# A change to a kernel

A Trainium2 kernel in raw Bass. Each change is traced through the code before it is run; then its result is given, and at the end why.

## The inputs

From the reference program:

~~~python
D_MODEL = 1024
BATCH = 1
SEQ = 256
DEPTH = 1
MEM_LEN = 256
EPS = 1e-6
S5_WIDTH = 512
S5_GROUP = 16
S5_GROUPS = S5_WIDTH // S5_GROUP
S5_STATE = 64
SGU_WIDTH = 1024
SGU_HEADS = 8
SGU_HEAD_DIM = SGU_WIDTH // SGU_HEADS
CHUNK = 128
XATTN_HEADS = 4
XATTN_HEAD_DIM = D_MODEL // XATTN_HEADS
D_FF = ((8 * D_MODEL // 3 + 255) // 256) * 256
OFF_U = S5_WIDTH
OFF_V = OFF_U + SGU_WIDTH
OFF_GA = OFF_V + SGU_WIDTH
OFF_GB = OFF_GA + D_MODEL
IN_COLS = OFF_GB + D_MODEL
DEPTH_2 = 2
HEAD_DIM = 64
NA_HEADS = 8
NA_WIDTH = NA_HEADS * HEAD_DIM
GRID_W = 64
NA_KH_MAX = 8
NA_KW = 16
NA_QCOLS = 16
NA_KCOLS = NA_QCOLS + NA_KW
SW_HEADS = 8
SW_KV_HEADS = 2
SW_GROUP = SW_HEADS // SW_KV_HEADS
SW_WIDTH = SW_HEADS * HEAD_DIM
SW_KV_WIDTH = SW_KV_HEADS * HEAD_DIM
SW_WINDOW = 128
SW_BLOCK = 128
ROT_DIM = HEAD_DIM // 4
ROPE_THETA = 500000.0
OFF_QNA = NA_WIDTH
OFF_KNA = 2 * NA_WIDTH
OFF_VNA = 3 * NA_WIDTH
OFF_QSW = OFF_VNA + SW_WIDTH
OFF_KSW = OFF_QSW + SW_KV_WIDTH
def setup_inputs(seed=0):
    out = dict(first_inputs(seed))
    for name, value in second_inputs(seed + 1).items():
        if name != "x":
            out[name + "_2"] = value
    return out
def setup_inputs(seed=0):
    import zlib
    import numpy as np
    out = dict(_drawn_inputs(seed))
    spreads = {}
    factors = {'mix_norm_g': 4.813,
     's5_lam_re': 64.0,
     's5_lam_im': 25.248,
     's5_log_step': 28.939,
     's5_b_re': 40.496,
     's5_b_im': 40.928,
     's5_c_re': 40.96,
     's5_c_im': 40.208,
     'sgu_ln_g': 8.0,
     'sgu_ln_b': 8.0,
     'sgu_bias': 7.67,
     'xattn_norm_g': 8.0,
     'mem_norm_g': 8.0,
     'ffn_norm_g': 4.039,
     'final_norm_g': 2.759,
     'emb_ln_g_2': 2.87,
     'emb_ln_b_2': 2.811,
     'b_gate_2': 8.0,
     'na_rpb_2': 8.0,
     'sw_sink_2': 8.0,
     'w_branch_na_2': 3.361,
     'w_branch_sw_2': 4.879,
     'w_out_2': 2.759}
    for name, (base, spread) in spreads.items():
        noise = np.random.default_rng([zlib.crc32(name.encode()), seed]).standard_normal(out[name].shape)
        drawn = base * np.exp(spread * noise) if base else spread * noise
        out[name] = __import__('jax').numpy.asarray(drawn.astype(out[name].dtype))
    for name, factor in factors.items():
        out[name] = (out[name] * factor).astype(out[name].dtype)
    return out
~~~

## The kernel

This version passes the check below. Parts that the changes do not touch are left out, as marked.

~~~python
from contextlib import ExitStack
import numpy as np
import concourse.bass as bass
from concourse import mybir
P = 128
TOK = 256
TB = TOK // P
D = 1024
KD = D // P
SLOTS = 7
CHUNK_F = 2048
BANKS = 8
# ... lines 13 to 28 left out
MOE_CHUNKS = 3 * MOE_PER
# ... lines 30 to 33 left out
PAIR_N = 8
# ... lines 35 to 41 left out
def ffn_order(steps):
    out = [("gate", 0), ("up", 0)]
    for s in range(1, steps):
        out += [("gate", s), ("up", s), ("down", s - 1)]
    return out + [("down", steps - 1)]
FF_ORDER = ffn_order(FF_STEPS)
def ffn_chunks(name):
    return [("k2" if part == "down" else "k8", f"{name}_{part}", s) for part, s in FF_ORDER]
def moe_chunks(e):
    out = []
    for part, step in moe_order():
        kind, name = ("k2", "moe_down") if part == "down" else ("k8", "moe_" + part)
        out.append((kind, name, e * MOE_PER + step))
    return out
def moe_order():
    out = []
    for s in range(MOE_PER):
        out += [("gate", s), ("up", s)]
        if s >= 2:
            out.append(("down", s - 2))
    return out + [("down", MOE_PER - 2), ("down", MOE_PER - 1)]
MOE_ORDER = moe_order()
MOE_N = {c: n for n, c in enumerate(MOE_ORDER)}
MOE_FREED = [n + 2 if part == "gate" else n + 1 for n, (part, s) in enumerate(MOE_ORDER)]
# ... lines 66 to 69 left out
def plan_chunks():
# ... lines 71 to 76 left out
    for layer in range(2):
        c += [("k8", f"w_in_{layer}", i) for i in range(17)]
# ... lines 79 to 85 left out
def split_plan():
    out = [((("k8", "w_" + n, i)), (n, i)) for n in ("out", "q", "xo") for i in range(4)]
    for m in range(2):
        units = [(f"projb{m}", i) for i in range(5)] + [(f"{n}{m}", i) for n in ("qk", "ga") for i in range(4)]
        units += [(f"gb{m}", 2 * i + 1) for i in range(4)]
        out += [(("k8", f"w_in_{m}", i), unit) for i, unit in enumerate(units)]
# ... lines 92 to 95 left out
def plan_units():
# ... lines 97 to 104 left out
    u.append(("xa", 1))
    u += [("bu", i) for i in range(8)] + [("zu", 0)] + [("bu", i) for i in range(8, BLK // 2)]
    add("kmat", 1)
    u += [("zu", i) for i in range(1, 4)]
    add("ga", 4)
    add("gb", 4)
    add("k", 4)
    add("v", 4)
    add("sgu", 4)
    add("y", 4)
    add("pb", 3)
    add("glu", 2)
    u.append(("pb", 3))
    add("pa", 4)
    turned_units(u, "out", "t_xattn")
    u += [("q", 0), ("t_xattn", 3)]
    u += [("q", i) for i in range(1, 4)]
    attention_units(u, "x", 4)
    turned_units(u, "xo", "t_ffn")
    u.append(("t_ffn", 3))
    for m in range(2):
        u += [(f"t_in{m}", 0), (f"t_in{m}", 1), (f"projb{m}", 0), (f"projb{m}", 1), (f"t_in{m}", 2), (f"t_in{m}", 3)]
        u += [(f"projb{m}", i) for i in range(2, 5)]
# ... lines 128 to 134 stand in the diff
        add(f"last{m}", TB)
        add(f"t_mid{m}", 4)
    add("router", 1)
    add("pos", 1)
    return u
def turned_units(u, name, turned):
    for i in range(4):
        u.append((name, i))
        if i >= 1:
            u.append((turned, i - 1))
def attention_units(u, name, heads, gate=None):
    for i in range(-1, heads + 2):
        if i + 1 < heads:
            u.append((name + "_s", i + 1))
        if 0 <= i - 1 < heads:
            u.append((name + "_t", i - 1))
        if 0 <= i - 2 < heads:
            u.append((name + "_o", i - 2))
# ... lines 153 to 159 stand in the diff
            u += [(name + "_t", 2 * j - 2), (name + "_t", 2 * j - 1)]
        if 0 <= j < PAIR_N:
            u.append((gate, j))
        if j == PAIR_N:
            u += [(after, 0), (after, 1)]
        if j >= 1:
            u.append((name + "_o", j - 1))
    u += [(after, 2), (after, 3)]
CHUNKS = plan_chunks()
CHUNK_AT = {c: n for n, c in enumerate(CHUNKS)}
UNITS = plan_units()
SPLIT = split_plan()
SPLIT_AT = {c: n for n, (c, _) in enumerate(SPLIT)}
BORROWED = {SPLIT_AT[("k8", f"w_in_{m}", 2)]: (m + 1) * FF_STEPS for m in range(2)}
assert FF_ORDER.index(("up", FF_STEPS - 1)) % SPLITS == 0
WP_EARLY = (FF_ORDER.index(("gate", FF_STEPS - 2)), FF_ORDER.index(("down", FF_STEPS - 3)),
            FF_ORDER.index(("down", FF_STEPS - 2)))
XF_USES = ["out", "t_xattn", "x_o", "t_ffn", "t_in0", "out0", "t_mid0", "t_in1", "out1"]
UNIT_AT = {u: n for n, u in enumerate(UNITS)}
MOE_C0 = CHUNK_AT[("k8", "moe_gate", 0)]
assert len(CHUNKS) % SLOTS == 0 and MOE_C0 % SLOTS == 0 and MOE_CHUNKS % SLOTS == 0
assert len(CHUNK_AT) == len(CHUNKS) and len(UNIT_AT) == len(UNITS)
def build(nc, a, out):
    with ExitStack() as ctx:
        def sb(name, shape, dt=F32):
            return ctx.enter_context(nc.sbuf_tensor(name, shape, dt))
        def sem(name):
            return ctx.enter_context(nc.semaphore(name))
# ... lines 188 to 219 left out
        with ExitStack() as early:
            def region(name, shape, dt=F32):
                return early.enter_context(nc.sbuf_tensor(name, shape, dt))
# ... lines 223 to 233 left out
        with ExitStack() as dense:
            def operand(name, shape):
                return dense.enter_context(nc.sbuf_tensor(name, shape, F32R))
# ... lines 237 to 239 left out
            dense.enter_context(nc.sbuf_tensor("constants_stay_1", [P, 8192], F32))
# ... lines 241 to 302 left out
        before = big[:, 15968:16096]
# ... lines 304 to 414 left out
        def moe_parts(n, high, low):
# ... lines 416 to 420 left out
            at = (n - half) % SLOTS
            both = ring[:, at:at + 2, :] if at + 1 < SLOTS else ring[:, ::-at, :]
# ... lines 423 to 426 left out
        passes = [("x", 4), ("at0", PAIR_N), ("at1", PAIR_N)]
# ... lines 428 to 434 left out
        def sink_col(m, i):
            head = i // 2 + 4 * (i % 2)
            return sink[:, m, head:head + 1]
        block = ctx.enter_context(nc.Block())
        @block.sync
        def _(sp):
# ... lines 441 to 475 left out
        def _(pool):
# ... lines 477 to 485 left out
            def norm_load(m, which, used):
                pool.wait_ge(xn_ready, used)
                for n in range(2):
                    at = 3 + 4 * m + 2 * which + n
                    pool.dma_start(bc[:, 2 * which + n, :], a["bc"][at:at + 1, :].to_broadcast([P, D])
# ... lines 491 to 500 left out
        def _(pe):
# ... lines 502 to 564 left out
            def split_a(unit, chunk, tiles=(0, 1), x_h=xf_h, x_l=xf_l):
                if 0 in tiles:
                    open_unit(pe, unit)
                wh, wl = split_chunk(chunk)
                for j in tiles:
                    for k in range(KD):
                        for i, (w, x) in enumerate(((wh, x_h), (wh, x_l), (wl, x_h))):
                            last = nc.tensor.matmul(bank(unit)[:, j * TOK:(j + 1) * TOK], w[:, k, j * P:(j + 1) * P],
                                                    x[:, k, :], start=(k == i == 0), stop=(k == KD - 1 and i == 2))
                            if i == j == k == 0:
                                release(last, chunk)
                if 1 in tiles:
                    close_unit(last, unit)
# ... lines 578 to 587 left out
            def split_b_block(unit, chunk, b, at, x_h=xf_h, x_l=xf_l, turned=None):
                wh, wl = split_chunk(chunk)
                for k in range(KD):
                    if turned is not None and k % 4 == 0:
                        evacuated(pe, (turned, 2 * b + k // 4))
                    for i, (x, w) in enumerate(((x_h, wh), (x_h, wl), (x_l, wh))):
                        last = nc.tensor.matmul(bank(unit)[:, at * 256:(at + 1) * 256],
# ... lines 595 to 613 left out
            def turned_b(name, turned, x_h, x_l):
                for i in range(1 if name == "out" else 0, 4):
                    open_unit(pe, (name, i))
                    for b in range(TB):
                        last = split_b_block((name, i), ("k8", "w_" + name, i), b, b, x_h, x_l)
                        if b == 0 and i >= 1:
                            turn((turned, i - 1), name)
                    close_unit(last, (name, i))
            def first_a(out, w_parts, x_h, x_l, turned, added, used):
                wh, wl = w_parts
                for ks in (range(0, 6), range(6, KD)):
                    if ks[0] == 6:
                        evacuated(pe, (turned, 3))
                    for j in range(2):
# ... lines 628 to 634 left out
                        if ks[0] == 0 and j == 0:
                            turn((turned, 3), added)
# ... lines 637 to 652 left out
            def attention(name, heads, kd, q_of, k_of, v_of, dblocks):
                g0 = head0[name]
                for i in range(-1, heads + 2):
                    if i + 1 < heads:
                        u = (name + "_s", i + 1)
                        open_unit(pe, u)
                        for b in range(TB):
                            for k in range(kd):
                                last = nc.tensor.matmul(bank(u)[:, b * 256:(b + 1) * 256],
                                                        q_of(i + 1, k)[:, b * P:(b + 1) * P], k_of(i + 1, k),
                                                        start=(k == 0), stop=(k == kd - 1))
                        close_unit(last, u)
                    if 0 <= i - 1 < heads:
                        u = (name + "_t", i - 1)
                        g = g0 + i - 1
                        pe.wait_ge(prob_ready, g + 1)
                        open_unit(pe, u)
                        for m in range(TB):
                            for b in range(TB):
                                last = nc.tensor.transpose(
                                    bank(u)[:, (2 * m + b) * P:(2 * m + b + 1) * P],
                                    prob[:, g % 2, b, m * P:(m + 1) * P], ident[:, :])
                        close_unit(last, u)
                    if 0 <= i - 2 < heads:
                        u = (name + "_o", i - 2)
                        g = g0 + i - 2
                        evacuated(pe, (name + "_t", i - 2))
                        open_unit(pe, u)
                        for j in range(dblocks):
                            for m in range(TB):
                                last = nc.tensor.matmul(bank(u)[:, j * TOK:(j + 1) * TOK],
# ... lines 684 to 692 stand in the diff
                            evacuated(pe, turned)
                        for i in heads:
                            open_unit(pe, (name + "_s", i))
                        for b in range(TB):
                            for i in heads:
                                last = nc.tensor.matmul(bank((name + "_s", i))[:, b * 256:(b + 1) * 256],
                                                        q_of(i)[:, b * P:(b + 1) * P], k_of(i),
                                                        start=True, stop=True)
                                if b == TB - 1:
                                    close_unit(last, (name + "_s", i))
                    if j >= 1:
                        g = g0 + j - 1
                        pe.wait_ge(prob_ready, g + 1)
                        for hd in range(2):
                            u = (name + "_t", 2 * j - 2 + hd)
                            open_unit(pe, u)
                            for m in range(TB):
                                for b in range(TB):
                                    last = nc.tensor.transpose(
                                        bank(u)[:, (2 * m + b) * P:(2 * m + b + 1) * P],
                                        att[(j - 1) % 2][:, 2 * hd + b, m * P:(m + 1) * P], ident[:, :])
                            close_unit(last, u)
                    if 0 <= j < PAIR_N:
                        gate_half(j)
                    if j == PAIR_N:
                        early()
                    if j >= 1:
                        u = (name + "_o", j - 1)
                        evacuated(pe, (name + "_t", 2 * j - 2))
                        evacuated(pe, (name + "_t", 2 * j - 1))
                        open_unit(pe, u)
                        for m in range(TB):
                            for hd in range(2):
                                last = nc.tensor.matmul(bank(u)[64 * hd:64 * hd + 64, 0:TOK],
                                                        v_of(2 * j - 2 + hd, m), probT[:, hd, m, :],
                                                        start=(m == 0), stop=(m == TB - 1))
                        close_unit(last, u)
# ... lines 730 to 773 left out
            def ffn(name, next_unit, raw=False):
# ... lines 775 to 777 left out
                for n, (part, s) in enumerate(FF_ORDER):
# ... lines 779 to 787 left out
                    if part == "gate" and s >= 2:
# ... lines 789 to 795 left out
                    else:
                        half_step(name, n, 2 * (s % 2) + (part == "up"), g_full if part == "gate" else u_full)
# ... lines 798 to 852 left out
            for i in range(4):
                form_a(("ga", i), ("k8", "w_in", 10 + i), xT)
# ... lines 855 to 874 left out
            for q in range(4):
# ... lines 876 to 883 left out
                for odd in range(2):
                    for r in range(2):
                        for i in range(4):
                            fwd, bwd = 4 * q + i, PAIRS + 4 * q + i
                            same, at = (fwd, states[:, :, r, fwd]) if odd else (bwd, states[:, ::-1, r, bwd])
                            nc.tensor.matmul(out[i][odd], cw[:, r, same, :], at, start=False, stop=False,
# ... lines 890 to 916 left out
            for i in range(1, 4):
                split_a(("q", i), ("k8", "w_q", i), x_h=xq_h, x_l=xq_l)
# ... lines 919 to 926 left out
            for m in range(2):
                for b in range(TB):
                    pe.wait_ge(acc_free, 2 * m + b + 1)
                    pe.wait_ge(xn_ready, 1 + 4 * m + b)
                    block_transposes(f"t_in{m}", h, b)
                    for i in range(2):
                        if b == 0:
                            open_unit(pe, (f"projb{m}", i))
                        last = split_b_block((f"projb{m}", i), ("k8", f"w_in_{m}", i), b, b,
                                             turned=f"t_in{m}" if i == 0 else None)
                        if b == TB - 1:
                            close_unit(last, (f"projb{m}", i))
                for i in range(2, 5):
                    split_b((f"projb{m}", i), ("k8", f"w_in_{m}", i))
                for i in range(4):
                    split_a((f"qk{m}", i), ("k8", f"w_in_{m}", 5 + i))
                for i in range(3):
                    split_a((f"ga{m}", i), ("k8", f"w_in_{m}", 9 + i))
                pe.wait_ge(qk_roped, m + 1)
                for u in range(3):
                    open_unit(pe, (f"t_sw{m}", u))
                    for j in range(2 if u < 2 else 1):
                        for b in range(TB):
                            last = nc.tensor.transpose(
# ... lines 951 to 957 stand in the diff
                    evacuated(pe, (f"at{m}_o", 3))
                    form_a4(f"bna{m}", ("k4", f"w_na_{m}", 0), onT, 0)
                evacuated(pe, (f"qk{m}", 3))
                pair_attention(f"at{m}",
                               lambda i: (qnT if i < 8 else qsT)[64 * (i % 2):64 * (i % 2) + 64, i % 8 // 2, :],
                               lambda i: (knT[64 * (i % 2):64 * (i % 2) + 64, i // 2, :] if i < 8 else
# ... lines 964 to 970 stand in the diff
                    form_a4(f"bsw{m}", ("k4", f"w_sw_{m}", c), osT, 2 * c)
                first_b((f"out{m}", 0), ("k8", f"w_out_{m}", 0), 4 * (m + 1))
                for i in range(1, 3):
                    split_b((f"out{m}", i), ("k8", f"w_out_{m}", i))
                for b in range(TB):
                    open_unit(pe, (f"last{m}", b))
                    close_unit(split_b_block((f"last{m}", b), ("k8", f"w_out_{m}", 3), b, 0), (f"last{m}", b))
                if m == 0:
                    for b in range(TB):
                        pe.wait_ge(xn_ready, 3 + b)
                        block_transposes("t_mid0", h, b)
                    evacuated(pe, ("t_mid0", 3))
                    ffn("dense", UNIT_AT[("t_in1", 0)])
            pe.wait_ge(loads["consts"], 80)
            open_unit(pe, ("router", 0))
            for b in range(TB):
                pe.wait_ge(xn_ready, 7 + b)
                block_transposes("t_mid1", h, b)
                evacuated(pe, ("t_mid1", 2 * b + 1))
                for k in range(KD):
                    last = nc.tensor.matmul(bank(("router", 0))[:, b * 8:(b + 1) * 8], xT[:, k, b * P:(b + 1) * P],
                                            wr[:, k, :], start=(k == 0), stop=(k == KD - 1))
# ... lines 993 to 1029 left out
            def half_product(p, half, s):
                wh, wl = split_pair(p, ("gate", "up")[half], s, 4)
# ... lines 1032 to 1109 left out
        def _(act):
# ... lines 1111 to 1142 left out
                    free_unit(last, (u0, u))
            def out_of(u, dst, func):
                take_unit(act, u)
                free_unit(nc.scalar.activation(dst, halves(bank(u)), func), u)
            def attention(name, heads, dst_of):
                g0 = head0[name]
                for i in range(heads + 2):
                    if i < heads:
                        g = g0 + i
                        act.wait_ge(negm_ready, g + 1)
                        for b in range(TB):
                            last = nc.scalar.activation(prob[:, g % 2, b, :],
                                                        bank((name + "_s", i))[:, b * 256:(b + 1) * 256], ACT.Exp,
                                                        bias=negm[:, g % 2, b:b + 1], scale=q_scale[:, 0, b:b + 1],
                                                        accum_out=ssum[:, g % 2, b:b + 1])
                        last.then_inc(exp_ready, 1)
                    if 0 <= i - 1 < heads:
                        u, g = (name + "_t", i - 1), g0 + i - 1
                        take_unit(act, u)
                        last = nc.scalar.activation(probT[:, g % 2, :, :], halves(bank(u)), ACT.Copy)
                        free_unit(last, u)
                    if 0 <= i - 2 < heads:
# ... lines 1165 to 1171 stand in the diff
                        for hd in range(2):
                            u = (name + "_t", 2 * j - 2 + hd)
                            take_unit(act, u)
                            last = nc.scalar.activation(probT[:, hd, :, :], halves(bank(u)), ACT.Copy)
                            free_unit(last, u)
                    if j + 1 < PAIR_N:
                        i = j + 1
                        act.wait_ge(negm_ready, g0 + i + 1)
                        for hd in range(2):
                            if sink_of(2 * i + hd) is not None:
                                nc.scalar.activation(esink[:, i % 2, 2 * hd:2 * hd + 2],
                                                     negm[:, i % 2, 2 * hd:2 * hd + 2], ACT.Exp,
                                                     bias=sink_of(2 * i + hd))
                        for n in range(2 * TB):
                            last = nc.scalar.activation(att[i % 2][:, n, :], att[i % 2][:, n, :], ACT.Exp,
# ... lines 1187 to 1192 stand in the diff
                        u = (name + "_o", j - 1)
                        take_unit(act, u)
                        free_unit(nc.scalar.activation(dst_of(j - 1), bank(u)[:, 0:TOK], ACT.Copy, scale=0.5), u)
                    if 0 <= j < PAIR_N and j % 2 == 1:
                        wp_part()
            def wf_part(name, n):
                at = CHUNK_AT[ffn_chunks(name)[n]]
                act.wait_ge(slot_full[at % SLOTS], 16 * (at // SLOTS + 1))
                if n >= SPLITS:
                    act.wait_ge(chunk_used, at - SPLITS + 1)
                nc.scalar.activation(wf_h[:, n % SPLITS, :], ring[:, at % SLOTS, :], ACT.Copy).then_inc(wf_high, 1)
            def high_part(p, n):
                gate = MOE_ORDER[n % MOE_CHUNKS][0] == "gate"
                for c in ((n, n + 1) if gate else (n,)):
                    act.wait_ge(slot_full[c % SLOTS], p * (16 * MOE_CHUNKS // SLOTS)
                                + 16 * (MOE_C0 // SLOTS + c // SLOTS + 1))
                src, high, _ = moe_parts(n, w_h, w_l)
                nc.scalar.activation(high, src, ACT.Copy).then_inc(w_high, 1)
            parts = [0]
            def wp_part():
                n = parts[0]
                parts[0] += 1
                at = CHUNK_AT[SPLIT[n][0]]
                act.wait_ge(slot_full[at % SLOTS], 16 * (at // SLOTS + 1))
                if n in BORROWED:
                    act.wait_ge(u_full, BORROWED[n])
                elif n >= 2:
                    take_unit(act, SPLIT[n - 2][1])
                nc.scalar.activation(wp_slot(n)[0], ring[:, at % SLOTS, :], ACT.Copy).then_inc(wp_high, 1)
# ... lines 1222 to 1237 left out
            def ffn(name, raw=False):
                f0 = ff0[name]
                for n, (part, s) in enumerate(FF_ORDER):
                    if part == "gate":
# ... lines 1242 to 1252 left out
                    if n in WP_EARLY:
                        wp_part()
# ... lines 1255 to 1320 left out
            for i in range(4):
                out_of(("ga", i), gaT[:, 2 * i:2 * i + 2, :], ACT.Sigmoid)
# ... lines 1323 to 1336 left out
            for _ in range(2):
                wp_part()
            merged_high(0)
            for u in range(3):
                wp_part()
                copy_turned(("t_xattn", u), xq_h, 2)
            wp_part()
            load_sqrt()
            copy_turned(("t_xattn", 3), xq_h, 2)
            for i in range(4):
                if i < 3:
                    wp_part()
# ... lines 1349 to 1352 left out
            wp_part()
            wf_part("ffn", 0)
            for u in range(2):
                wp_part()
# ... lines 1357 to 1368 left out
            for m in range(2):
# ... lines 1370 to 1376 left out
                for i in range(2):
                    if i == 1:
                        wp_part()
                    out_of((f"projb{m}", i), v_na[:, :, i * 256:(i + 1) * 256], ACT.Copy)
                for i in range(2):
                    wp_part()
                    out_of((f"projb{m}", 2 + i), qk_t[:, :, i * 256:(i + 1) * 256], ACT.Copy)
                u = (f"projb{m}", 4)
                wp_part()
# ... lines 1386 to 1389 left out
                for i in range(2):
                    wp_part()
                    u = (f"qk{m}", i)
                    take_unit(act, u)
                    free_unit(nc.scalar.activation(qnT[:, 2 * i:2 * i + 2, :], halves(bank(u)), ACT.Copy,
                                                   scale=HSCALE), u)
                for i in range(2):
                    wp_part()
                    out_of((f"qk{m}", 2 + i), knT[:, 2 * i:2 * i + 2, :], ACT.Copy)
                def gate(i):
                    take_unit(act, (f"ga{m}", i))
                    for j in range(2):
                        k = 2 * i + j
                        last = nc.scalar.activation(gaT[:, k, :], bank((f"ga{m}", i))[:, j * TOK:(j + 1) * TOK],
                                                    ACT.Tanh, bias=bgate[:, m, k:k + 1], scale=0.5)
                    free_unit(last, (f"ga{m}", i))
                for i in range(3):
                    wp_part()
                    gate(i)
                for u in range(3):
                    take_unit(act, (f"t_sw{m}", u))
                    if u < 2:
                        last = nc.scalar.activation(qsT[:, 2 * u:2 * u + 2, :], halves(bank((f"t_sw{m}", u))), ACT.Copy,
                                                    scale=HSCALE)
# ... lines 1414 to 1428 stand in the diff
                load_sqrt()
                if m == 0:
                    for n in range(SPLITS - 1):
                        wf_part("dense", n)
                    for b in range(TB):
                        std_block(b)
                        copy_xf_block("t_mid0", b)
                    wf_part("dense", SPLITS - 1)
                    ffn("dense")
                else:
                    for b in range(TB):
                        std_block(b)
                        copy_T_block("t_mid1", xT, b)
            for n in range(AHEAD):
                high_part(0, n)
            act.wait_ge(rexp_in, 1)
            nc.scalar.activation(rt[:, 8, :, 0], rt[:, 7, :, 0], ACT.Exp).then_inc(rexp_out, 1)
            f0 = ff0["moe"]
            def move_xe(n):
                act.wait_ge(gathered, n)
                nc.scalar.activation(xe_h[:, :, :].rearrange("p (b k) m -> p b (k m)", b=2), psum[:, 6:8, :],
                                     ACT.Copy).then_inc(xe_high, 1)
# ... lines 1451 to 1463 left out
            def one_expert(p, first):
                for n in range(-1, MOE_CHUNKS):
                    part, s = MOE_ORDER[n] if n >= 0 else ("", 0)
                    if (part, s) == ("gate", 0) and not first:
# ... lines 1468 to 1495 left out
        def _(dve):
# ... lines 1497 to 1565 left out
            def attention(name, heads):
                g0 = head0[name]
                for i in range(heads + 2):
                    if i < heads:
                        g = g0 + i
                        u = (name + "_s", i)
# ... lines 1572 to 1575 left out
                    if 0 <= i - 1 < heads:
# ... lines 1577 to 1579 left out
                        for b in range(TB):
                            last = V.tensor_scalar(prob[:, g % 2, b, :], prob[:, g % 2, b, :],
                                                   rsum[:, g % 2, b:b + 1], None, ALU.mult)
                            if b == 0:
                                free_unit(last, (name + "_s", i - 1))
# ... lines 1585 to 1587 left out
            def pair_attention(name, bias_of, sink_of):
                g0 = head0[name]
                for i in range(PAIR_N):
                    at = att[i % 2]
                    if i >= 2:
                        take_unit(dve, (name + "_t", 2 * i - 3))
                    for hd in range(2):
                        u = (name + "_s", 2 * i + hd)
                        least = sink_of(2 * i + hd)
                        take_unit(dve, u)
                        for b in range(TB):
                            n = 2 * hd + b
                            last = V.tensor_tensor_reduce(at[:, n, :], bank(u)[:, b * 256:(b + 1) * 256],
                                                          bias_of(2 * i + hd)[:, b, :], 1.0,
                                                          -3.0e38 if least is None else least, ALU.add, ALU.max,
                                                          mx[:, i % 2, n:n + 1])
                        free_unit(last, u)
                    evacuated(dve, u)
                    V.tensor_scalar(negm[:, i % 2, :], mx[:, i % 2, :], -1.0, None, ALU.mult).then_inc(negm_ready, 1)
                    if i in (3, 5, 7):
                        wp_rest()
                    dve.wait_ge(exp_ready, g0 + i + 1)
                    ss, rs = ssum[:, i % 2, :], rsum[:, i % 2, :]
                    if sink_of(2 * i) is not None:
                        link(V.tensor_tensor(ss, ss, esink[:, i % 2, :], ALU.add))
# ... lines 1613 to 1618 stand in the diff
                rests[0] += 1
                dve.wait_ge(wp_high, n + 1)
                high, low = wp_slot(n)
                V.tensor_tensor(low, ring[:, CHUNK_AT[SPLIT[n][0]] % SLOTS, :],
                                high.bitcast(F32), ALU.subtract).then_inc(wp_split, 1)
            def merged_rest(use, i):
                dve.wait_ge(xf_high, 4 * XF_USES.index(use) + i + 1)
                V.tensor_tensor(xf_l[:, 2 * i:2 * i + 2, :], gaT[:, 2 * i:2 * i + 2, :],
                                xf_h[:, 2 * i:2 * i + 2, :].bitcast(F32), ALU.subtract).then_inc(m_split, 1)
            def xf_rest_of(unit, use, i, x_h, x_l, gain=None):
                take_unit(dve, unit)
                dve.wait_ge(xf_high, 4 * XF_USES.index(use) + i + 1)
                high = x_h[:, 2 * i:2 * i + 2, :].bitcast(F32)
                if gain is None:
                    last = V.tensor_tensor(x_l[:, 2 * i:2 * i + 2, :], halves(bank(unit)), high, ALU.subtract)
                else:
                    for j in range(2):
                        k = 2 * i + j
                        last = V.scalar_tensor_tensor(x_l[:, k, :], bank(unit)[:, j * TOK:(j + 1) * TOK],
                                                      gains[:, gain, k:k + 1], high[:, j, :], ALU.mult, ALU.subtract)
                free_unit(last, unit)
            def first_half_stats(b):
                V.bn_stats(st[:, b, 0, :], h[:, b, 0:512])
            def wf_rest(name, n):
                at = CHUNK_AT[ffn_chunks(name)[n]]
                dve.wait_ge(wf_high, wf0[name] + n + 1)
                V.tensor_tensor(wf_l[:, n % SPLITS, :], ring[:, at % SLOTS, :], wf_h[:, n % SPLITS, :].bitcast(F32),
# ... lines 1646 to 1652 left out
            def ffn(name, raw=False):
                f0 = ff0[name]
                for n, (part, s) in enumerate(FF_ORDER):
                    if part == "gate" and raw:
# ... lines 1657 to 1669 left out
                    if n in WP_EARLY[:2]:
                        wp_rest()
# ... lines 1672 to 1811 left out
            for u in range(4):
                take_unit(dve, ("sgu", u))
                gate = bank(("sgu", u)).rearrange("p (j b m) -> p j b m", j=2, b=TB)
                link(V.tensor_tensor(gate, gate, sbias[:, 2 * u:2 * u + 2, :].unsqueeze(2).to_broadcast([P, 2, TB, P]),
# ... lines 1816 to 1839 left out
            for _ in range(2):
                wp_rest()
# ... lines 1842 to 1852 left out
            for i in range(3):
                residual(("out", i), i)
                wp_rest()
# ... lines 1856 to 1862 left out
            wp_rest()
# ... lines 1864 to 1866 left out
            for _ in range(3):
                wp_rest()
            attention("x", 4)
            wp_rest()
            wf_rest("ffn", 0)
            for i in range(3):
                residual(("xo", i), i)
                if i < 2:
                    wp_rest()
# ... lines 1876 to 1906 left out
                V.scalar_tensor_tensor(h[:, b, :], z_t[:, b, :], mv[:, b, 0:1], bc[:, 2, :], ALU.subtract, ALU.mult)
                block_rstd(b)
                V.scalar_tensor_tensor(h[:, b, :], h[:, b, :], rstd[:, one], bc[:, 3, :], ALU.mult, ALU.add
                                       ).then_inc(xn_ready, 1)
            dve.wait_ge(xn_ready, 2)
            dve.wait_ge(loads["consts"], 80)
            dve.wait_ge(loads["sink"], 16)
            for m in range(2):
                xf_rest_block(f"t_in{m}", 1)
                for _ in range(6):
                    wp_rest()
                evacuated(dve, (f"projb{m}", 4))
                heads = qk_t[:, :, 0:640].rearrange("p b (h d) -> p b h d", d=64)
                for b in range(TB):
                    x1, x2 = heads[:, b, :, 0:8], heads[:, b, :, 8:16]
                    cos = rope[:, b, 0, :].unsqueeze(1).to_broadcast([P, 10, 8])
                    sin = rope[:, b, 1, :].unsqueeze(1).to_broadcast([P, 10, 8])
                    t = [rtmp[:, n, b, 0:80].rearrange("p (h f) -> p h f", f=8) for n in range(4)]
                    V.tensor_tensor(t[0], x1, cos, ALU.mult)
                    V.tensor_tensor(t[1], x2, sin, ALU.mult)
                    V.tensor_tensor(t[2], x2, cos, ALU.mult)
                    link(V.tensor_tensor(t[3], x1, sin, ALU.mult))
# ... lines 1929 to 1935 stand in the diff
                               lambda i: sink_col(m, i - 8) if i >= 8 else None)
                wp_rest()
                evacuated(dve, (f"gb{m}", PAIR_N - 1))
                for i in range(4):
                    take_unit(dve, (f"bna{m}", i))
                    gs = gaT[:, 2 * i:2 * i + 2, :]
                    last = V.scalar_tensor_tensor(gs, gs, 1.0, halves(bank((f"bna{m}", i))), ALU.add, ALU.mult)
                    free_unit(last, (f"bna{m}", i))
                for i in range(4):
                    take_unit(dve, (f"bsw{m}", i))
                    gs = gbT[:, 2 * i:2 * i + 2, :]
                    last = V.scalar_tensor_tensor(gs, gs, 1.0, halves(bank((f"bsw{m}", i))), ALU.add, ALU.mult)
                    free_unit(last, (f"bsw{m}", i))
                    evacuated(dve, (f"bsw{m}", i))
                    ms = gaT[:, 2 * i:2 * i + 2, :]
                    V.tensor_tensor(ms, ms, gs, ALU.add).then_inc(m_ready, 1)
                    merged_rest(f"out{m}", i)
                for i in range(3):
                    if i < 2:
                        wp_rest()
                    residual((f"out{m}", i), i, ALPHA)
                    if i == 1:
                        evacuated(dve, (f"out{m}", 1))
# ... lines 1959 to 2082 left out
            def one_expert(p, first):
                for n in range(-1, MOE_CHUNKS):
                    part, s = MOE_ORDER[n] if n >= 0 else ("", 0)
                    if (part, s) == ("gate", 0) and not first:
# ... lines 2087 to 2103 left out
                    if part == "gate" and s - 1 in SCATTER_AT and not first:
# ... lines 2105 to 2143 left out
def layout(i):
# ... lines 2145 to 2151 left out
    w["dense_gate"], w["dense_up"], w["dense_down"] = (f[f"ffn_w_{n}_2"][0] for n in ("gate", "up", "down"))
    w["moe_gate"], w["moe_up"], w["moe_down"] = (f[f"moe_w_{n}_2"][0] for n in ("gate", "up", "down"))
    for m in range(2):
        x = f["w_in_2"][m]
        w[f"w_in_{m}"] = np.concatenate([x[:, 1024:1536], x[:, 1536:2048][:, per], x[:, 2048:2304],
# ... lines 2157 to 2211 left out
~~~

## The check

Each version is built for the chip and then run in the instruction-level simulator with its race detector on. The run must end, and the outputs must be finite and agree with the reference within bounds. A version can fail by a data race, a semaphore race, a deadlock, NaN or inf, wrong values, a read of memory that it has not written, or a refusal by the build. The simulator fills memory that was never written with NaN and refuses most reads of bytes that still belong to an earlier tile. The race detector takes semaphore waits and drains, with what follows from them, as order. Queue order serves between TensorE's matmuls and transposes, except in the row-tile case below; on another engine it does not order a compute instruction's write after an earlier compute instruction's read, whatever the distance. It also counts as data races, when nothing orders them, two engines on one PSUM bank and 32-partition quadrant, reads included; two matmuls from different row tiles of one tiling mode into one bank and quadrant; and two Pool instructions in which different Q7 cores both read or both write the same 16 partitions, the cores being counted from each operand's start partition. A wait on an engine's compute instruction covers its earlier compute instructions. Most reads of SBUF or PSUM bytes last written under another tensor's name are refused, padding included.

## Change 1, to the kernel above

~~~diff
--- before.py
+++ after.py
@@ -128,7 +128,7 @@
         add(f"qk{m}", 4)
         add(f"ga{m}", 3)
         add(f"t_sw{m}", 3)
-        u.append((f"ga{m}", 3))
+        u += [(f"at{m}_s", 0), (f"at{m}_s", 1), (f"ga{m}", 3)]
         pair_units(u, f"at{m}", f"gb{m}", f"bna{m}")
         add(f"bsw{m}", 4)
         add(f"out{m}", 3)
@@ -153,7 +153,7 @@
         if gate is not None and 0 <= i < 16 and i % 4 == 1:
             u.append((gate, i // 4))
 def pair_units(u, name, gate, after):
-    for j in range(-1, PAIR_N + 1):
+    for j in range(PAIR_N + 1):
         if j + 1 < PAIR_N:
             u += [(name + "_s", 2 * j + 2), (name + "_s", 2 * j + 3)]
         if j >= 1:
@@ -684,9 +684,11 @@
                                                         v_of(i - 2, j, m), probT[:, g % 2, m, :],
                                                         start=(m == 0), stop=(m == TB - 1))
                         close_unit(last, u)
-            def pair_attention(name, q_of, k_of, v_of, turned, gate_half, early):
+            def pair_attention(name, q_of, k_of, v_of, turned, last_gate, gate_half, early):
                 g0 = head0[name]
                 for j in range(-1, PAIR_N + 1):
+                    if j == 0:
+                        last_gate()
                     if j + 1 < PAIR_N:
                         heads = (2 * j + 2, 2 * j + 3)
                         if heads[0] == 8:
@@ -951,7 +953,8 @@
                                 bank((f"t_sw{m}", u))[:, (2 * j + b) * P:(2 * j + b + 1) * P],
                                 qk_t[:, b, (2 * u + j) * P:(2 * u + j + 1) * P], ident[:, :])
                     close_unit(last, (f"t_sw{m}", u))
-                split_a((f"ga{m}", 3), ("k8", f"w_in_{m}", 12))
+                def last_gate():
+                    split_a((f"ga{m}", 3), ("k8", f"w_in_{m}", 12))
                 def half_gate(j):
                     split_half((f"gb{m}", j), ("k8", f"w_in_{m}", 13 + j // 2), j % 2)
                 def first_branch():
@@ -964,7 +967,7 @@
                                           ksT[64 * (i % 2):64 * (i % 2) + 64, :]),
                                lambda i, mb: (v_na[:, mb, i * 64:(i + 1) * 64] if i < 8 else
                                               v_sw[:, mb, (i % 2) * 64:(i % 2) * 64 + 64]),
-                               (f"t_sw{m}", 2), half_gate, first_branch)
+                               (f"t_sw{m}", 2), last_gate, half_gate, first_branch)
                 form_a4(f"bna{m}", ("k4", f"w_na_{m}", 1), onT, 2)
                 evacuated(pe, (f"at{m}_o", PAIR_N - 1))
                 for c in range(2):
@@ -1165,7 +1168,7 @@
                         u = (name + "_o", i - 2)
                         take_unit(act, u)
                         nc.scalar.activation(dst_of(i - 2), halves(bank(u)), ACT.Copy).then_inc(xf_high, 1)
-            def pair_attention(name, dst_of, sink_of, gate_half):
+            def pair_attention(name, dst_of, sink_of, last_gate, gate_half):
                 g0 = head0[name]
                 for j in range(-1, PAIR_N + 1):
                     if j >= 1:
@@ -1187,6 +1190,8 @@
                                                         bias=negm[:, i % 2, n:n + 1],
                                                         accum_out=ssum[:, i % 2, n:n + 1])
                         last.then_inc(exp_ready, 1)
+                    if j == -1:
+                        last_gate()
                     if 0 <= j < PAIR_N:
                         gate_half(j)
                     if j >= 1:
@@ -1414,15 +1419,16 @@
                     else:
                         last = nc.scalar.activation(ksT, bank((f"t_sw{m}", u))[:, 0:TOK], ACT.Copy)
                     free_unit(last, (f"t_sw{m}", u))
-                wp_part()
-                gate(3)
+                def last_gate():
+                    wp_part()
+                    gate(3)
                 def gate_b(j):
                     u = (f"gb{m}", j)
                     take_unit(act, u)
                     free_unit(nc.scalar.activation(gbT[:, j, :], bank(u)[:, 0:TOK], ACT.Tanh,
                                                    bias=bgate[:, m, 8 + j:9 + j], scale=0.5), u)
                 pair_attention(f"at{m}", lambda j: (onT if j < 4 else osT)[:, j % 4, :],
-                               lambda i: sink_col(m, i - 8) if i >= 8 else None, gate_b)
+                               lambda i: sink_col(m, i - 8) if i >= 8 else None, last_gate, gate_b)
                 merged_high(4 + 4 * m)
                 for _ in range(2):
                     wp_part()
@@ -1613,6 +1619,8 @@
                     link(V.reciprocal(rs, ss))
                     V.tensor_tensor(at, at, rs.unsqueeze(2).to_broadcast([P, 2 * TB, TOK]), ALU.mult
                                     ).then_inc(prob_ready, 1)
+                    if i == 0:
+                        wp_rest()
             rests = [0]
             def wp_rest():
                 n = rests[0]
@@ -1929,7 +1937,7 @@
                     V.tensor_tensor(x1, t[0], t[1], ALU.subtract)
                     last = V.tensor_tensor(x2, t[2], t[3], ALU.add)
                 last.then_inc(qk_roped, 1)
-                for _ in range(7):
+                for _ in range(6):
                     wp_rest()
                 dve.wait_ge(loads["nab"], 16 * (m + 1))
                 pair_attention(f"at{m}", lambda i: nabias[:, i, :, :] if i < 8 else swmask,
~~~

### Trace

1. Hunks in order.
   - `plan_units`: s0 and s1 of `at{m}` placed before `("ga",3)`; banks follow list order.
   - `pair_units`: range starts at 0.
   - PE `pair_attention`: gains `last_gate`, called at j = 0 before s2/s3.
   - PE call site: `split_a(ga3, w_in 12)` becomes `last_gate`, passed in.
   - ACT `pair_attention`: calls `last_gate` at j = -1 after `exp_ready`.
   - ACT call site: `wp_part(); gate(3)` becomes `last_gate`.
   - DVE: one `wp_rest` moves from before the pair loop to the end of trip i = 0; 7 becomes 6.

2. Unit list against PE issue. The old j = -1 trip of `pair_units` appended only s0 and s1, since `j >= 1`, the gate test and `j == PAIR_N` all fail there. The new list is ga0, ga1, ga2, tsw0..2, s0, s1, ga3, s2, s3, gb0, s4, s5, t0, t1, gb1, o0. PE issues tsw0..2, then j = -1: s0, s1; j = 0: ga3, s2, s3, gb0; j = 1: s4, s5, t0, t1, gb1, o0. The last trip, j = 8, gives t14, t15, the early `bna` pair and o7 in both. Order agrees, no unit is doubled, and the total is unchanged, so later banks do not shift.

3. Banks, with ga0 as position 0 and 8 banks. s0 is 6 (after qk2), s1 is 7 (after qk3), ga3 is 8 (after ga0), s2 is 9 (after ga1), s3 is 10 (after ga2), gb0 is 11 (after tsw0), s4 and s5 follow tsw1 and tsw2, t0 is 14 (after s0), t1 is 15 (after s1), gb1 is 16 (after ga3), o0 is 17 (after s2). Every predecessor is freed by an ACT or DVE instruction placed before anything that needs its successor. qk2 and qk3 are freed on ACT before gate(0). The helper bodies are left out, but their arguments are unit names.

4. Which split number is the moved `wp_part`? `SPLIT` has per m projb0..4 (0..4), qk0..3 (5..8), ga0..3 (9..12), then gb1, gb3, gb5, gb7 (13..16). `WP_EARLY` has three parts, taken as 0, 1, 2; number 2 waits on `u_full` through `BORROWED`, which agrees. ACT then does 3 at projb1, 4 and 5 at projb2/3, 6 at projb4, 7..10 at qk0..3, 11, 12, 13 at ga0..2. The moved one is 14. Its wait is `take_unit(act, SPLIT[n - 2][1])`, relative 12, which is ga3.

5. DVE numbers. `WP_EARLY[:2]` gives 0 and 1; `range(6)` gives 2..7; the old seven give 8..14. The new six give 8..13 and the moved one is 14. The count per m stays the same, so the `rests` sequence is unbroken. `if i == 0: wp_rest()` runs once per pair call, before the ones at i = 3, 5, 7.

6. Does DVE block before s0? Rest 13 waits on high part 13, issued on ACT before gate(2) after ga2 closes. PE reaches ga2 without s0. DVE then takes s0 and s1, writes `at`, and raises `negm_ready`. The nab load wait stands as before.

7. Full cycle test. ACT: gates 0..2, tsw copies, wait `negm_ready >= g0+1`, four exps, `exp_ready`, then part 14 waiting for ga3. PE: s0, s1, then ga3, needing chunk 12 split (rest 12, among the six) and ga0's bank free. Neither needs exp. DVE: after `exp_ready` normalises, raises `prob_ready`, then rest 14 waits on high 14, which waits on ga3. All three advance. Had rest 14 stayed among seven, DVE would wait on ACT 14 while ACT waited for negm; the DVE hunk avoids that ring.

8. j = 0 on ACT: exp for i = 1 needs negm 2, which needs s2 and s3 on PE after ga3, plus DVE past rest 14. Both are reached. gate_half(0) takes gb0, issued after s3; gb0 uses w_in 13, rest 13 done. gb2 at j = 2 uses w_in 14. A middle trip, j = 3: ACT's `wp_part` comes after exp 4, and DVE rest 15 at i = 3 needs the j = 1 part, relative 15, which waits on gb1. The alignment there is unchanged.

9. Split buffer overwrite. Part 14 reuses 12's slot while PE may read 12 for ga3. ACT waits on ga3's close before writing high, and DVE's low write waits on that high part. PE matmuls complete in program order per the Trainium skill's TensorE page, so that close covers the reads. The ring slot of chunk 14 is released only after the gb2 matmul, which needs rest 14; the raw read is covered.

10. Operands of s0 and s1. `evacuated(pe, ("qk",3))` still precedes `pair_attention`, and ACT wrote `qnT` and `knT` before that increment. `qsT`/`ksT` are used from head 8, guarded by `turned`. s0 and s1 use row tiles 0 and 64 in separate banks 6 and 7; s2 and s3 likewise. ga3 lies in a third bank, so no row-tile pair shares one.

11. Does DVE's earlier write of `att[0]` lose an order? Formerly it followed ga3's close through rest 14. Now it follows the closes of s0 and s1, which cover the tsw transposes and everything before on PE. ga3 reads only `xf` and the wp slot. `xf` is still read by gb0..gb7 in the old order while `att` is written, so they cannot overlap in the passing code. The allocation of `att` is left out; nothing printed places it over slot 12.

12. `gaT` rows 6 and 7 are written later by gate(3). Their reader on DVE waits `evacuated(dve, ("gb",7))`, an ACT increment after gate(3). ga3's bank is freed before gb1 opens. `gate` and `wp_part` are in scope, and each closure is called in its own m iteration. Same-engine neighbours: DVE rest 14 follows the normalise and touches only ring and wp; trip i = 1 touches `att[1]`. ACT part 14 writes wp, disjoint from the exps' `att` and `ssum`.

13. Weighing. No cycle, count or bank mismatch appears. The riskiest new access is the part 14 write into the slot read by the deferred ga3, closed by `take_unit(act, SPLIT[n - 2][1])`. What remains is an unseen alias of `att`. The forecast is a clean run.

Verdict before the run: it passes the check (chance of passing: 88 in 100).

### Result

The version passed the check. It also gave the right result on a Trainium2 chip.

## Why change 1 passed

A near version deadlocked:

~~~text
DeadlockException: Deadlock detected!
simulate(): machine quiescent with 14 timeline(s) still parked — deadlock:
  Core 0: ACT waits for DVE, DVE waits for ACT.
  The program has branches, so an instruction said to be still to come may never run.
  Core 0: ACT is stuck at I-10588 (Activation, kernel.py:1189): negm_ready (Sem163) is 4 and must be >= 5. DVE I-12630 (TensorScalarPtr, kernel.py:1612) would add 1, but comes 10 instructions after I-12621, where DVE is stuck; 15 more instructions would add to it.
[cut]
~~~

From that version to this one:

~~~diff
--- before.py
+++ after.py
@@ -1620,4 +1620,6 @@
                     V.tensor_tensor(at, at, rs.unsqueeze(2).to_broadcast([P, 2 * TB, TOK]), ALU.mult
                                     ).then_inc(prob_ready, 1)
+                    if i == 0:
+                        wp_rest()
             rests = [0]
             def wp_rest():
@@ -1936,5 +1938,5 @@
                     last = V.tensor_tensor(x2, t[2], t[3], ALU.add)
                 last.then_inc(qk_roped, 1)
-                for _ in range(7):
+                for _ in range(6):
                     wp_rest()
                 dve.wait_ge(loads["nab"], 16 * (m + 1))
~~~

The easiest break was a ring between ACT and DVE. ACT now runs `last_gate()` (split part 14, then `gate(3)`) after the first pair's exponentials, and those start with `act.wait_ge(negm_ready, g0 + i + 1)`. DVE's matching rest waits with `dve.wait_ge(wp_high, n + 1)`, so it must come after DVE has raised `negm_ready` for that pair.

The count is 0 and 1 in the `ffn` early parts, 2 to 7 before the rope, 8 to 13 in `for _ in range(6)`, and 14 under `if i == 0: wp_rest()`.

The near version kept `range(7)`, so rest 14 stood before `pair_attention`. Its message fits. With g0 = 4 after the four heads of "x", ACT needs `negm_ready` >= 5 and finds 4. The DVE instruction that would add 1, the `negm` scaling, lies 10 instructions behind the one where DVE is stuck. The 15 further increments are the rest of 2 × 8 pairs. That the stuck instruction is rest 14 is likely; the message does not print its wait.

PE is outside the ring. It issues s0, s1, then ga3, which needs rest 12. Part 14 waits for ga3 through `SPLIT[n - 2]`, and ga3 needs no exponential. The rule comes from the code's waits and in-order queues; the message confirms it.

The trace in hindsight. Step 7 decided it: it followed part 14, ga3 and rest 14 across the three engines, and named the ring that the near version then showed. Steps 4 and 5 supplied the right numbers (high 14 waits for ga3; the six rests are 8 to 13). Step 9's reuse of one slot by parts 12 and 14, and its ring release after gb2, rest on the left-out `wp_slot` and `split_half`. Step 11's doubt about where `att` lies rests on a left-out allocation; the checker's pass settles for this run that no race arose, and the chip run gave right values. Step 3's bank waits lean on left-out helper bodies.

To carry over. When work on one engine is moved behind a wait on a second engine, number the second engine's paired steps and check that the one waiting for the moved work comes after the increment the first engine needs.
